# A change to a kernel

A Trainium2 kernel in raw Bass. Each change is traced through the code before it is run; then its result is given, and at the end why.

## The inputs

From the reference program:

~~~python
D_MODEL = 1024
BATCH = 1
SEQ = 512
DEPTH = 1
DEC_BATCH = 8
DEC_SEQ = 8
PAST_LEN = 2048
PAGE_SIZE = 128
ATT_WIDTH = D_MODEL // 2
SSM_WIDTH = D_MODEL - ATT_WIDTH
HEAD_DIM = 64
N_HEADS = ATT_WIDTH // HEAD_DIM
BRANCHES = ((128, 1), (512, 4), (2048, 16))
MAX_WINDOW = 2048
BLK = 128
SSM_GROUP = 16
N_SSM_GROUPS = SSM_WIDTH // SSM_GROUP
SSM_STATE = 64
DT_MIN = 0.001
DT_MAX = 0.1
PEER_HEADS = 8
N_KEYS = 128
N_EXPERTS = N_KEYS * N_KEYS
PEER_TOPK = 16
D_KEY = 256
PEER_BLOCK = 128
PLE_DIM = 256
ALPHA = (2 * DEPTH) ** 0.25
BETA = (8 * DEPTH) ** -0.25
LN_EPS = 1e-5
kernel_name = "hybrid_s5_dilated_peer_decoder_step"
~~~

The reference program's inputs, by name, type and shape:

~~~text
x_prompt: float32 [1, 512, 1024]
x_sample: float32 [8, 8, 1024]
cache_k: float32 [1, 8, 2048, 8, 64]
cache_v: float32 [1, 8, 2048, 8, 64]
state_ssm_re: float32 [1, 8, 32, 64]
state_ssm_im: float32 [1, 8, 32, 64]
p_prompt: float32 [1, 1, 512, 256]
p_sample: float32 [1, 8, 8, 256]
w_in: float32 [1, 1024, 2048]
b_in: float32 [1, 2048]
lam_re: float32 [1, 32, 64]
lam_im: float32 [1, 32, 64]
log_dt: float32 [1, 32]
ssm_b_re: float32 [1, 32, 64, 16]
ssm_b_im: float32 [1, 32, 64, 16]
ssm_c_re: float32 [1, 32, 16, 64]
ssm_c_im: float32 [1, 32, 16, 64]
ssm_d: float32 [1, 32, 16]
w_glu: float32 [1, 512, 512]
b_glu: float32 [1, 512]
g_att_out: float32 [1, 512]
g_ssm_out: float32 [1, 512]
w_out: float32 [1, 1024, 1024]
b_out: float32 [1, 1024]
ln1_g: float32 [1, 1024]
ln1_b: float32 [1, 1024]
w_pq: float32 [1, 1024, 2048]
sub_keys1: float32 [1, 128, 128]
sub_keys2: float32 [1, 128, 128]
peer_u: float32 [1, 16384, 1024]
peer_v: float32 [1, 16384, 1024]
w_ple: float32 [1, 256, 1024]
w_ple_gate: float32 [1, 1024, 1024]
ln2_g: float32 [1, 1024]
ln2_b: float32 [1, 1024]
~~~

## The kernel

This version passes the check below. Parts that the changes do not touch are left out, as marked.

~~~python
from contextlib import ExitStack
import numpy as np
import concourse.bass as bass
from concourse import mybir
F32 = mybir.dt.float32
U32 = mybir.dt.uint32
ALU = mybir.AluOpType
ACT = mybir.ActivationFunctionType
AX = mybir.AxisListType
P = 128
D = 1024
DC = D // P
AW = 512
CT = AW // P
NH, HD = 8, 64
SEQ, NB, NT = 512, 8, 8
ST = NB * NT
TOK = SEQ + ST
QB = SEQ // P
BLOCKS = QB + 1
PAST = 2048
BRANCHES = ((128, 1), (512, 4), (2048, 16))
NG, GC, NS = 32, 16, 64
SJ = NG * NS // P
COLD = (PAST - 512) // 2
NK = COLD + 512
KT = NK // P
SK = NK + ST
PLE = 256
PH, PK = 8, 16
EXP = PH * PK
NKEY = 128
ALPHA = 2.0 ** 0.25
EPS = 1e-5
RING = 8
HALF = RING // 2
PAIR = 2
STEPS = QB * EXP + EXP // 2
# ... lines 39 to 44 stand in the diff
def column(i, at, n):
    return slice(i * RING + at, i * RING + at + n) if isinstance(i, int) else bass.ds(i * RING + at, n)
def block_of(half_turn):
    return half_turn * HALF // EXP
def turns(engine, h0, h1, half_turn):
    if h0 % 2 and h0 < h1:
        half_turn(h0 // 2, 1)
        h0 += 1
    if h1 - h0 >= 4:
        with engine.Fori(h0 // 2, h1 // 2) as i:
            for x in range(2):
                half_turn(i, x)
        h0 = h1 // 2 * 2
    for h in range(h0, h1):
        half_turn(h // 2, h % 2)
def tokens_of(b):
    return b * P, (P if b < QB else ST)
def k_turn(b):
    return 2 * b - (b > 0)
def v_turn(b):
    return 2 * b + 2 - (b == NB - 1)
CACHE_TURNS = sorted([("k", b) for b in range(NB)] + [("v", b) for b in range(NB)],
# ... lines 67 to 120 left out
def build(nc, A):
    ctx = ExitStack()
    with ctx:
        def sb(name, shape, dt=F32):
            return ctx.enter_context(nc.sbuf_tensor(name, shape, dt))
        def sem(name):
            return ctx.enter_context(nc.semaphore(name))
        W = sb("W", [P, 4, 4096])
        R = sb("R", [P, 16384])
        E = sb("E", [P, 19456])
# ... lines 131 to 151 left out
        small = sb("small", [P, 16])
        xT = view(E, 0, DC, TOK)
        mixT = xT
# ... lines 155 to 193 left out
        pbias = view(R, 0, NH, SEQ)
# ... lines 195 to 203 left out
        kcS = [view(R, 5120 * n, CT, NK) for n in range(3)]
        vcS = [view(R, 5120 * n, KT, AW) for n in range(3)]
        rows1 = view(R, 5120 * (v_turn(NB - 1) % 3), 3, D)
        wout = [view(R, 5120 * (k_turn(NB - 1) % 3), DC, 512), view(R, 5120 * (v_turn(NB - 2) % 3), DC, 512)]
        ring = [view(R, 2 * D * ((r + 2) % RING), 2 * D) for r in range(RING)]
        pbuf = view(Wf, 0, 2, SK)
        ptS = view(Wf, 2688, 2, KT * ST + ST)
        atok = view(Wf, 4096, 2, AW)
        qblk = view(Wf, 5120, NB, CT, ST)
        sbias = view(Wf, 7168, NK + NB * ST)
        xs = [view(Wf, 8960 + 1024 * i, SJ, ST) for i in range(2)]
        poolt2 = view(Wf, 11008, SJ, ST)
        oS = view(Wf, 4096, P)
        sq = view(Wf, 8960, CT, TOK)
        sg = [view(Wf, 11264, TOK), view(R, 15360, TOK)]
        Bt = Wf[:, 3 * 4096:4 * 4096].rearrange("p (j x n) -> p j x n", j=SJ, x=2)
        glu = view(Wf, 3 * 4096, CT, 512)
        ple = view(Wf, 2 * 4096, 2, D)
        pT = view(Wf, 2 * 4096 + 2048, 2, TOK)
        sgm = view(Wf, 2 * 4096 + 3200, 512)
        gp = view(Wf, 3 * 4096, 4, D)
        asc = view(Wf, 12032, CT, ST)
        h0 = sb("h0", [P, 2, SJ, NB])
# ... lines 227 to 234 stand in the diff
        in_w_first = sem("in_w_first")
        in_rows1, in_xr = sem("in_rows1"), sem("in_xr")
        in_out = [sem(f"in_out{i}") for i in range(2)]
        in_gate, in_rows2, in_keys = sem("in_gate"), sem("in_rows2"), sem("in_keys")
        in_pq = [sem(f"in_pq{i}") for i in range(4)]
        ysem, outs, kv_left = sem("ysem"), sem("outs"), sem("kv_left")
        os_zero, so_copied, so_turned = sem("os_zero"), sem("so_copied"), sem("so_turned")
        proj_full = sem("proj_full")
        q_done, k_done, v_done, u_done = (sem(n) for n in ("q_done", "k_done", "v_done", "u_done"))
        dve_chain, act_chain, pool_chain = sem("dve_chain"), sem("act_chain"), sem("pool_chain")
        trig_arg, trig_done, exp_done = sem("trig_arg"), sem("trig_done"), sem("exp_done")
        ssm_exp_in = sem("ssm_exp_in")
        tables_done = sem("tables_done")
        sc_full, sc_biased, p_ready, p_turned, pt_ready, o_full, o_normed, inverted = (
            sem(n) for n in ("sc_full", "sc_biased", "p_ready", "p_turned", "pt_ready", "o_full", "o_normed",
                             "inverted"))
        at_full, at_done = sem("at_full"), sem("at_done")
        bu_full, bu_used, hs_ready, y_full, y_used = (
            sem(n) for n in ("bu_full", "bu_used", "hs_ready", "y_full", "y_used"))
        ones_set, qblk_zero, qblk_set = sem("ones_set"), sem("qblk_zero"), sem("qblk_set")
        sbu_full, sbu_used, sx_ready, sy_full, sy_used = (
            sem(n) for n in ("sbu_full", "sbu_used", "sx_ready", "sy_full", "sy_used"))
        ss_full, ss_biased, sp_exp, sp_ready, sp_turned, spt_ready, so_full, so_used = (
            sem(n) for n in ("ss_full", "ss_biased", "sp_exp", "sp_ready", "sp_turned", "spt_ready", "so_full", "so_used"))
        z_ready, glu_full, sig_ready, mixed, sq_full, ssq_ready, rms_root, rms_ready = (
            sem(n) for n in ("z_ready", "glu_full", "sig_ready", "mixed", "sq_full", "ssq_ready", "rms_root", "rms_ready"))
        out_full, out_used, var_ready, ln_root, h_ready = (
# ... lines 262 to 268 stand in the diff
        gx_ready, gexp_done, picked, packed = (sem(n) for n in ("gx_ready", "gexp_done", "picked", "packed"))
        hdup = sem("hdup")
        staged, granted, slot_free, dotted, gelued, weighed, diagonal = (
            sem(n) for n in ("staged", "granted", "slot_free", "dotted", "gelued", "weighed", "diagonal"))
        landed = [sem(f"landed{r}") for r in range(RING)]
        y_var, y_root, y_made = sem("y_var"), sem("y_root"), sem("y_made")
        acc_used = sem("acc_used")
        PROJ = ([("q", c) for c in range(CT)] + [("k", c) for c in range(CT)]
                + [("v", b) for b in range(BLOCKS)] + [("u", c) for c in range(CT)])
        UNITS = [(qb, h) for qb in range(QB) for h in range(NH)]
        block = ctx.enter_context(nc.Block())
        @block.sync
        def _(sp):
            def load(dst, src, s):
                sp.dma_start(dst, src).then_inc(s, 16)
# ... lines 284 to 290 stand in the diff
            load(W[:, PART_SLOT[1], :], A["w_in"][1], in_w[1])
            load(ident[:, :], A["ident"], in_const)
            load(fold[:, :], A["fold"], in_const)
            load(iota[:, :], A["iota"], in_const)
            load(vrow, A["vrow"], in_vrow)
            load(W[:, PART_SLOT[2], :], A["w_in"][2], in_w[2])
            load(Craw, A["Ct"], in_ssm)
            load(h0[:, :, :, :], A["h0"], in_ssm)
            load(W[:, PART_SLOT[3], :], A["w_in"][3], in_w[3])
            load(pbias, A["pbias"], in_pb)
            sp.wait_ge(proj_full, CT)
            load(Bt, A["Bt"], in_Bt)
            sp.wait_ge(v_done, BLOCKS)
            for b in range(BLOCKS):
                t0, n = tokens_of(b)
                sp.dma_start(A["v_out"][t0:t0 + n, :], vS[0:n, b, :]).then_inc(kv_left, 16)
            sp.wait_ge(k_done, CT)
            sp.dma_start(A["k_out"], kT).then_inc(kv_left, 16)
            sp.wait_ge(proj_full, len(PROJ))
            load(sbias[0:ST], A["sbias"], in_sb)
            sp.wait_ge(sc_biased, len(UNITS))
            for n, (kind, b) in enumerate(CACHE_TURNS):
                if n == 1:
                    sp.wait_ge(y_used, 4 * QB)
                if n >= 3:
                    what, b0 = CACHE_TURNS[n - 3]
                    sp.wait_ge(ss_full if what == "k" else so_full, b0 + 1)
                if kind == "k":
                    load(kcS[n % 3], A["kc"][b][:, :, 0:NK], in_cache[n % 3])
                else:
                    load(vcS[n % 3], A["vc"][b][:, 0:KT, :], in_cache[n % 3])
                if n == 5:
                    sp.wait_ge(sbu_full, 2)
                    load(glu, A["glu"], in_glu)
            sp.wait_ge(ss_full, NB)
            load(wout[0], A["w_out"][0].rearrange("p (c n) -> p c n", c=DC), in_out[0])
            sp.wait_ge(so_full, NB - 1)
            load(wout[1], A["w_out"][1].rearrange("p (c n) -> p c n", c=DC), in_out[1])
            sp.wait_ge(glu_full, CT)
            load(W[:, 3, :], A["w_pq"][0], in_pq[0])
# ... lines 331 to 333 left out
            for b in range(BLOCKS):
                t0, n = tokens_of(b)
                load(hS[0:n, b, :], A["x_rows"][t0:t0 + n, :], in_xr)
            load(keysT, A["keysT"], in_keys)
            sp.wait_ge(so_full, NB)
            load(rows1, A["rows1"], in_rows1)
            load(W[:, 0, :], A["w_pq"][1], in_pq[1])
            sp.wait_ge(so_turned, NB)
            load(W[:, 1, :], A["w_pq"][2], in_pq[2])
            sp.wait_ge(sq_full, 1)
            load(W[:, 2, :], A["w_pq"][3], in_pq[3])
            sp.wait_ge(out_full, BLOCKS)
            load(rows2, A["rows2"], in_rows2)
            sp.wait_ge(hs_ready, 4 * QB + 1)
# ... lines 348 to 351 left out
            sp.dma_start(hS[ST:P, QB, :], hS[0:ST, QB, :]).then_inc(hdup, 16)
            sp.wait_ge(picked, 4 * BLOCKS)
            c0 = QB * EXP
# ... lines 355 to 357 left out
            load(W[:, 0, :], A["w_gate"][0], in_gate)
            load(W[:, 1, :], A["w_gate"][1], in_gate)
            load(ple, A["w_ple"], in_gate)
            load(pT, A["pT"], in_gate)
# ... lines 362 to 368 left out
        def _(pool):
            n_link = [0]
            def link(ins):
                n_link[0] += 1
                ins.then_inc(pool_chain, 1)
                pool.wait_ge(pool_chain, n_link[0])
            nc.gpsimd.memset(ones[:, :], 1.0).then_inc(ones_set, 1)
            pool.wait_ge(proj_full, len(PROJ))
            nc.gpsimd.memset(qblk.rearrange("p a b c -> p (a b c)"), 0.0).then_inc(qblk_zero, 1)
            def wide(k, n):
                return sm[:, k, :].unsqueeze(2).broadcast_to([P, SJ, n])
            pool.wait_ge(at_done, QB)
# ... lines 381 to 396 left out
                tt(u1[:, 0], pr, wide(0, NB), ALU.mult)
                tt(u1[:, 1], pi, wide(1, NB), ALU.mult)
                tt(u2[:, 0], pi, wide(0, NB), ALU.mult)
                link(tt(u2[:, 1], pr, wide(1, NB), ALU.mult))
                tt(vr[:, :, :, t], vr[:, :, :, t], u1[:, 0], ALU.add)
                link(tt(vi[:, :, :, t], vi[:, :, :, t], u2[:, 0], ALU.add))
                tt(vr[:, :, :, t], vr[:, :, :, t], u1[:, 1], ALU.subtract)
                link(tt(vi[:, :, :, t], vi[:, :, :, t], u2[:, 1], ALU.add))
            nc.gpsimd.tensor_copy(xs_last[0], vr[:, :, :, NT - 1])
            nc.gpsimd.tensor_copy(xs_last[1], vi[:, :, :, NT - 1]).then_inc(sx_ready, 1)
            pool.wait_ge(out_full, BLOCKS)
            with pool.Fori(0, STEPS // RING) as i:
                for half in range(2):
                    pool.wait_ge(staged, 2 * i + half + 1)
                    for s in range(HALF):
                        r = half * HALF + s
                        pool.wait_ge(slot_free, i * RING + (r + 1))
                        pool.sem_inc(granted, 1)
                        pool.indirect_dma_start(
                            ring[r], None, A["uv"],
                            bass.IndirectOffsetOnAxis(ap=stage[:, half, s:s + 1], axis=0),
                        ).then_inc(landed[r], 16)
# ... lines 419 to 425 stand in the diff
            for n, (kind, c) in enumerate(PROJ):
                part = "qkvu".index(kind)
                if n == 0:
                    pe.wait_ge(in_w_first, 16)
                elif n == 1:
                    pe.wait_ge(in_w[0], 16)
                elif c == 0:
                    pe.wait_ge(in_w[part], 16)
                if n >= 2:
                    wait_used(n - 2)
                a = bank[:, 2 * (n % 2), :]
                w = W[:, PART_SLOT[part], :].rearrange("p (c n) -> p c n", c=DC)
                if kind == "v":
                    t0, m = tokens_of(c)
                    for k in range(DC):
# ... lines 441 to 446 stand in the diff
                last.then_inc(proj_full, 1)
            def scores(i):
                qb, h = UNITS[i]
                p0, c = 64 * (h % 2), h // 2
                if i >= 2:
                    pe.wait_ge(sc_biased, i - 1)
                mm(bank[:, i % 2, 0:P * (qb + 1)], qT[p0:p0 + 64, c, qb * P:qb * P + P],
                   kT[p0:p0 + 64, c, 0:P * (qb + 1)], start=True, stop=True).then_inc(sc_full, 1)
            def turn_probs(i):
                qb, _ = UNITS[i]
                pe.wait_ge(p_ready, i + 1)
                if i >= 2:
                    pe.wait_ge(pt_ready, i - 1)
                for k in range(qb + 1):
                    last = nc.tensor.transpose(bank[:, 2 + i % 2, k * P:k * P + P],
                                               pbuf[:, i % 2, k * P:k * P + P], ident[:, :])
                last.then_inc(p_turned, 1)
            def values(i):
                qb, h = UNITS[i]
                pe.wait_ge(pt_ready, i + 1)
                if i >= 1:
                    pe.wait_ge(o_normed, i)
                o = bank[:, 4, 0:HD]
                for k in range(qb + 1):
                    last = mm(o, ptS[:, i % 2, k * P:k * P + P], vS[:, k, h * HD:h * HD + HD],
                              start=(k == 0), stop=(k == qb))
                last.then_inc(o_full, 1)
            def turn_att(qb):
                pe.wait_ge(o_normed, NH * (qb + 1))
                pe.wait_ge(y_used, 4 * (qb + 1))
                for c in range(CT):
                    last = nc.tensor.transpose(bank[:, 5, c * P:c * P + P],
                                               atok[:, qb % 2, c * P:c * P + P], ident[:, :])
                last.then_inc(at_full, 1)
            def ssm_in(n):
# ... lines 482 to 484 left out
                for x in range(2):
                    for j in range(4):
                        last = mm(bank[:, 6 + x, j * P:j * P + P], Bt[:, 4 * q + j, x, :],
                                  uT[:, q, b * P:b * P + P], start=True, stop=True)
                last.then_inc(bu_full, 1)
            def ssm_out(n):
                q = n % 4
                pe.wait_ge(hs_ready, n + 1)
                if n >= 1:
                    pe.wait_ge(y_used, n)
                if n >= 4 and n % 4 == 0:
                    pe.wait_ge(at_done, n // 4)
                for j in range(4):
                    t = 4 * q + j
                    for x, c in enumerate((Csc[:, t, 0, :], Cneg[:, t, :], Csc[:, t, 1, :], Csc[:, t, 1, :])):
                        last = mm(bank[32 * j:32 * j + 32, 5, 0:P], c, turned[n % 2][x][:, j, :],
                                  start=(x == 0), stop=(x == 3), skip_group_check=True)
                last.then_inc(y_full, 1)
            pe.wait_ge(q_done, CT)
            pe.wait_ge(k_done, CT)
            pe.wait_ge(v_done, BLOCKS)
            pe.wait_ge(u_done, CT)
            pe.wait_ge(in_const, 16 * 3)
            pe.wait_ge(in_Bt, 16)
# ... lines 509 to 527 stand in the diff
                else:
                    pe.wait_ge(sbu_used, 1)
                for j in range(SJ):
                    last = mm(bankf[:, 6 * 512 + j * ST:6 * 512 + (j + 1) * ST], Bt[:, j, x, :],
                              uT[:, j // 4, SEQ:TOK], start=True, stop=True)
                last.then_inc(sbu_full, 1)
            def s_scores(b):
                n = k_turn(b)
                keys = kcS[n % 3]
                pe.wait_ge(in_cache[n % 3], 16 * (n // 3 + 1))
                if b >= 1:
                    pe.wait_ge(ss_biased, b)
# ... lines 540 to 547 stand in the diff
                last.then_inc(ss_full, 1)
            def s_turn(b):
                pe.wait_ge(sp_ready, b + 1)
                if b >= 1:
                    pe.wait_ge(spt_ready, b)
                for k in range(KT + 1):
                    m = P if k < KT else ST
                    last = nc.tensor.transpose(bankf[0:m, 3 * 512 + k * ST:3 * 512 + (k + 1) * ST],
                                               pbuf[0:ST, b % 2, k * P:k * P + m], ident[0:ST, 0:ST])
                last.then_inc(sp_turned, 1)
            def s_values(b):
                n = v_turn(b)
                rows = vcS[n % 3]
                pe.wait_ge(spt_ready, b + 1)
                pe.wait_ge(in_cache[n % 3], 16 * (n // 3 + 1))
                if b >= 1:
                    pe.wait_ge(so_used, b)
                for c in range(CT):
                    o = bank[32 * c:32 * c + 16, 5, 0:P]
                    for k in range(KT + 1):
                        pt = ptS[:, b % 2, k * ST + 16 * c:k * ST + 16 * c + 16]
                        if k < KT:
                            mm(o, pt, rows[:, k, c * P:c * P + P], start=(k == 0), stop=False, skip_group_check=True)
                        else:
                            last = mm(o, pt[0:ST], vS[0:ST, QB, c * P:c * P + P], start=False, stop=True,
                                      skip_group_check=True)
                last.then_inc(so_full, 1)
            def s_turn_out(b):
                pe.wait_ge(so_copied, b + 1)
                nc.tensor.transpose(bank[:, 5, P:2 * P], oS, ident[:, :]).then_inc(so_turned, 1)
            def s_ssm_out():
                pe.wait_ge(sx_ready, 1)
                pe.wait_ge(sbu_used, 2)
                for j in range(SJ):
                    p0 = 32 * (j % 4)
                    for x in range(2):
                        last = mm(bank[p0:p0 + 32, 6, (j // 4) * ST:(j // 4 + 1) * ST], Craw[:, j, x, :],
                                  xs[x][:, j, :], start=(x == 0), stop=(x == 1), skip_group_check=True)
                last.then_inc(sy_full, 1)
            def glu_tile(c):
                if c == 0:
                    pe.wait_ge(in_glu, 16)
                    pe.wait_ge(z_ready, 1)
                else:
                    pe.wait_ge(sig_ready, c)
                for x in range(2):
                    for k in range(CT):
# ... lines 595 to 605 stand in the diff
                if b >= 1:
                    s_turn_out(b - 1)
                if b + 1 < NB:
                    s_scores(b + 1)
                if b == SSM_OUT_AT:
                    s_ssm_out()
                if b in GLU_BEFORE:
                    glu_tile(GLU_BEFORE[b])
                s_values(b)
                if b in GLU_AFTER:
                    glu_tile(GLU_AFTER[b])
            s_turn_out(NB - 1)
            pe.wait_ge(mixed, CT)
            pe.wait_ge(ones_set, 1)
            for b in range(BLOCKS):
                t0, m = tokens_of(b)
                for c in range(CT):
                    mm(bank[0:m, 7, b:b + 1], sq[:, c, t0:t0 + m], ones[:, 0:1], start=(c == 0), stop=(c == CT - 1))
            def project(b):
                t0, m = tokens_of(b)
                for half in range(2):
                    if b == 0:
                        pe.wait_ge(in_out[half], 16)
                    for part in range(2):
                        for k in range(CT):
                            last = mm(bank[0:m, OUT_BANK[b] + 2 * part + half, :],
# ... lines 632 to 652 left out
            def gate(b, half):
# ... lines 654 to 656 left out
                for k in range(2):
                    mm(bank[0:m, to + 1, :], pT[:, k, t0:t0 + m], ple[:, k, half * 512:half * 512 + 512],
                       start=(k == 0), stop=(k == 1))
                w = W[:, half, :].rearrange("p (c n) -> p c n", c=DC)
                for k in range(DC):
                    last = mm(bank[0:m, to, :], hT[:, k, 0:m], w[:, k, :], start=(k == 0), stop=(k == DC - 1))
# ... lines 663 to 665 left out
            def ask(b, c):
# ... lines 667 to 675 left out
                for j in range(4):
                    for k in range(DC):
                        last = mm(bank[:, (2, 0)[c % 2], j * P:j * P + m], w[:, k, j * P:j * P + P],
                                  hT[:, k, 0:m], start=(k == 0), stop=(k == DC - 1))
                last.then_inc(pq_full, 1)
            def match(b, c):
# ... lines 682 to 686 left out
                for j in range(4):
                    last = mm(bank[0:m, (3, 1)[c % 2], j * P:j * P + P], qpT[:, c % 2, j * P:j * P + m],
                              keysT[:, j % 2, :], start=True, stop=True)
                last.then_inc(s_full, 1)
            def experts(h0, h1):
                b = block_of(h0)
                _, m = tokens_of(b)
                acc = bankf[0:m, (4 + 2 * (b % 2)) * 512:(6 + 2 * (b % 2)) * 512]
                if h0 * HALF == b * EXP:
                    if b >= 2:
                        pe.wait_ge(acc_used, b - 1)
                    for half in range(2):
                        mm(acc[:, half * 512:half * 512 + 512], alpha_id[0:m, 0:m],
                           hS[0:m, b, half * 512:half * 512 + 512], start=True, stop=False, skip_group_check=True)
                def half_turn(i, x):
                    for r in range(HALF * x, HALF * x + HALF):
                        pe.wait_ge(diagonal, i * RING + (r + 1))
                        for half in range(2):
                            last = mm(acc[:, half * 512:half * 512 + 512], diag[:, r, 0:m],
# ... lines 706 to 709 left out
            pe.wait_ge(at_done, QB)
# ... lines 711 to 713 left out
            for c in range(CT):
                last = mm(bank[0:ST, 7, 8:9], asc[:, c, :], ones[:, 0:1], start=(c == 0), stop=(c == CT - 1))
# ... lines 716 to 746 left out
        def _(act):
            f = nc.scalar.activation
            n_link = [0]
            def link(ins):
                n_link[0] += 1
                ins.then_inc(act_chain, 1)
                act.wait_ge(act_chain, n_link[0])
            act.wait_ge(in_lam, 16)
# ... lines 755 to 759 left out
            act.wait_ge(in_cols, 16)
            for n, (kind, c) in enumerate(PROJ):
                if kind in "ku":
                    act.wait_ge(proj_full, n + 1)
                    dst, col = (kT, 4 + c) if kind == "k" else (uT, 8 + c)
                    f(dst[:, c, :].rearrange("p (x t) -> p x t", x=2), bank[:, 2 * (n % 2):2 * (n % 2) + 2, 0:WIDE],
# ... lines 766 to 768 left out
            for c in range(CT):
                for e in range(2):
                    last = nc.scalar.copy(
                        qblk[64 * e:64 * e + 64, :, c, (2 * c + e) * NT:(2 * c + e + 1) * NT],
                        qT[64 * e:64 * e + 64, c, SEQ:TOK].rearrange("p (b t) -> p b t", t=NT))
            last.then_inc(qblk_set, 1)
            def exps(i):
                qb, _ = UNITS[i]
                n = P * (qb + 1)
                act.wait_ge(sc_biased, i + 1)
                f(pbuf[:, i % 2, 0:n], pbuf[:, i % 2, 0:n], ACT.Exp, bias=small[:, i % 2:i % 2 + 1],
                  accum_out=small[:, 4 + i % 4:5 + i % 4]).then_inc(p_ready, 1)
            def copy_pt(i):
                qb, _ = UNITS[i]
                n = P * (qb + 1)
                act.wait_ge(p_turned, i + 1)
                if i >= 2:
                    act.wait_ge(o_full, i - 1)
                nc.scalar.copy(ptS[:, i % 2, 0:n], bank[:, 2 + i % 2, 0:n]).then_inc(pt_ready, 1)
            def norm_out(i):
                qb, h = UNITS[i]
                act.wait_ge(o_full, i + 1)
                act.wait_ge(inverted, i + 1)
                if h == 0 and qb >= 2:
                    act.wait_ge(at_done, qb - 1)
                f(atok[:, qb % 2, h * HD:h * HD + HD], bank[:, 4, 0:HD], ACT.Copy,
                  scale=small[:, 12 + i % 4:13 + i % 4]).then_inc(o_normed, 1)
            def att_out(qb):
                act.wait_ge(o_normed, NH * (qb + 1))
                link(f(asc.rearrange("p a b -> p (a b)"), atok[:, qb % 2, 0:CT * ST], ACT.Square,
                       accum_out=small[:, 8 + 2 * (qb % 2):9 + 2 * (qb % 2)]))
                f(asc.rearrange("p a b -> p (a b)"), atok[:, qb % 2, CT * ST:AW], ACT.Square,
                  accum_out=small[:, 9 + 2 * (qb % 2):10 + 2 * (qb % 2)])
                act.wait_ge(at_full, qb + 1)
                for c in range(CT):
# ... lines 804 to 820 stand in the diff
                act.wait_ge(ss_biased, b + 1)
                f(pbuf[0:ST, b % 2, :], pbuf[0:ST, b % 2, :], ACT.Exp, bias=small[0:ST, b % 2:b % 2 + 1],
                  accum_out=small[0:ST, 4 + b % 2:5 + b % 2]).then_inc(sp_exp, 1)
            def s_copy(b):
                act.wait_ge(sp_turned, b + 1)
                if b >= 2:
                    act.wait_ge(so_full, b - 1)
                nc.scalar.copy(ptS[:, b % 2, 0:KT * ST], bankf[:, 3 * 512:3 * 512 + KT * ST])
                nc.scalar.copy(ptS[0:ST, b % 2, KT * ST:(KT + 1) * ST],
                               bankf[0:ST, 3 * 512 + KT * ST:3 * 512 + (KT + 1) * ST]).then_inc(spt_ready, 1)
            def s_copy_out(b):
                act.wait_ge(so_full, b + 1)
                if b == 0:
                    act.wait_ge(os_zero, 1)
                else:
                    act.wait_ge(so_turned, b)
                for c in range(CT):
                    last = nc.scalar.copy(oS[32 * c:32 * c + 16], bank[32 * c:32 * c + 16, 5, 0:P])
                last.then_inc(so_copied, 1)
            def z_gelu():
                act.wait_ge(sy_used, 1)
                z = zT.rearrange("p a b -> p (a b)")
                f(z, z, ACT.Gelu_apprx_tanh).then_inc(z_ready, 1)
            def glu_gate(c):
                act.wait_ge(glu_full, c + 1)
                if c >= 2:
# ... lines 847 to 853 stand in the diff
                s_copy(b)
                if b - 1 in GLU_AFTER:
                    glu_gate(GLU_AFTER[b - 1])
                if b + 1 < NB:
                    s_exp(b + 1)
                if b == SSM_OUT_AT:
                    z_gelu()
                if b in GLU_BEFORE:
                    glu_gate(GLU_BEFORE[b])
            s_copy_out(NB - 1)
            def copy_ht(b, n):
                _, m = tokens_of(b)
                act.wait_ge(ht_full, n + 1)
                if 1 <= n <= BLOCKS:
                    act.wait_ge(pq_full, 4 * n)
                elif n > BLOCKS:
                    act.wait_ge(gate_full, 2 * (n - BLOCKS))
                src = bank[:, 0:2, :].rearrange("p a (b t) -> p (a b) t", b=4)
                nc.scalar.copy(hT[:, :, 0:m], src[:, :, 0:m]).then_inc(ht_ready, 1)
            def gate_turn(b):
                copy_ht(b, BLOCKS + b)
            def gate_out(b, half):
# ... lines 876 to 905 left out
            def experts(h0, h1):
                b = block_of(h0)
                _, m = tokens_of(b)
                sel = ident if b < QB else fold
                if (h1 + 1) * HALF < QB * EXP:
# ... lines 911 to 959 left out
        def _(dve):
# ... lines 961 to 964 left out
            def link(ins):
                n_link[0] += 1
                ins.then_inc(dve_chain, 1)
                dve.wait_ge(dve_chain, n_link[0])
# ... lines 969 to 974 left out
            dve.wait_ge(in_lam, 16)
# ... lines 976 to 1004 left out
            def q_done_job(c):
                n = PROJ.index(("q", c))
                dve.wait_ge(proj_full, n + 1)
                tsc(qT[:, c, :].rearrange("p (x t) -> p x t", x=2), bank[:, 2 * (n % 2):2 * (n % 2) + 2, 0:WIDE],
                    cols[:, c:c + 1], HD ** -0.5, ALU.add, ALU.mult).then_inc(q_done, 1)
            dve.wait_ge(in_cols, 16)
            for c in range(CT):
                q_done_job(c)
            dve.wait_ge(in_ssm, 16 * 2)
# ... lines 1014 to 1033 left out
            dve.wait_ge(in_vrow, 16)
# ... lines 1035 to 1049 left out
            nc.vector.memset(small[:, :], 0.0)
# ... lines 1051 to 1054 left out
            def add_bias(i):
                qb, h = UNITS[i]
# ... lines 1057 to 1060 left out
                link(nc.vector.tensor_tensor_reduce(
                    pbuf[:, i % 2, 0:m], bank[:, i % 2, 0:m], pbias[:, h, SEQ - m:SEQ], 1.0, NEG,
                    ALU.add, ALU.max, small[:, 2 + i % 2:3 + i % 2]))
                tsc(small[:, i % 2:i % 2 + 1], small[:, 2 + i % 2:3 + i % 2], -1.0, None, ALU.mult).then_inc(sc_biased, 1)
            def invert(i):
                dve.wait_ge(p_ready, i + 1)
                nc.vector.reciprocal(small[:, 12 + i % 4:13 + i % 4], small[:, 4 + i % 4:5 + i % 4]).then_inc(
                    inverted, 1)
            def keep_squares(qb):
                dve.wait_ge(at_done, qb + 1)
                tt(ssq[:, 0, qb:qb + 1], small[:, 8 + 2 * (qb % 2):9 + 2 * (qb % 2)],
                   small[:, 9 + 2 * (qb % 2):10 + 2 * (qb % 2)], ALU.add)
            def flat(x):
                return x.rearrange("p a b -> p (a b)")
            def scan(n):
# ... lines 1076 to 1108 left out
                tt(p_ic, t2, c_, ALU.mult).then_inc(hs_ready, 1)
            def carry(n):
                b, q = divmod(n, 4)
                j = slice(4 * q, 4 * q + 4)
                p_rc, p_is, p_rs, p_ic = (x[:, :, P - 1] for x in turned[n % 2])
                dve.wait_ge(hs_ready, n + 1)
                hl, hi = sm[:, 7, j], sm[:, 8, j]
                tt(hl, p_rc, p_is, ALU.subtract)
                link(tt(hi, p_rs, p_ic, ALU.add))
                k = 0 if b < QB - 1 else 10
                o = 16 if b < QB - 1 else 14
                tt(sm[:, 18, j], hl, sm[:, k, j], ALU.mult)
                tt(sm[:, 19, j], hi, sm[:, k + 1, j], ALU.mult)
                tt(sm[:, 12, j], hl, sm[:, k + 1, j], ALU.mult)
                link(tt(sm[:, 13, j], hi, sm[:, k, j], ALU.mult))
                tt(sm[:, o, j], sm[:, 18, j], sm[:, 19, j], ALU.subtract)
                mark(tt(sm[:, o + 1, j], sm[:, 12, j], sm[:, 13, j], ALU.add))
            def skip_term(n):
                b, q = divmod(n, 4)
                dve.wait_ge(y_full, n + 1)
                stt(zT[:, q, b * P:b * P + P], uT[:, q, b * P:b * P + P], cols[:, 24 + q:25 + q],
                    bank[:, 5, 0:P], ALU.mult, ALU.add).then_inc(y_used, 1)
# ... lines 1131 to 1162 stand in the diff
                link(nc.vector.reciprocal(small[0:ST, 12:13], small[0:ST, 4 + b % 2:5 + b % 2]))
                tsc(pbuf[0:ST, b % 2, :], pbuf[0:ST, b % 2, :], small[0:ST, 12:13], None, ALU.mult).then_inc(sp_ready, 1)
            def s_out(b):
                dve.wait_ge(so_turned, b + 1)
                for e in range(2):
                    src = bank[64 * e:64 * e + 64, 5, P:2 * P].rearrange("p (c g) -> p c g", c=CT)
                    last = nc.vector.tensor_copy(
                        mixT[64 * e:64 * e + 64, 0:CT, SEQ + b * NT:SEQ + (b + 1) * NT],
                        src[:, :, e * NT:(e + 1) * NT])
                last.then_inc(so_used, 1)
            def s_skip_term():
                dve.wait_ge(sy_full, 1)
                for q in range(CT):
                    last = stt(zT[:, q, SEQ:TOK], uT[:, q, SEQ:TOK], cols[:, 24 + q:25 + q],
                               bank[:, 6, q * ST:(q + 1) * ST], ALU.mult, ALU.add)
                last.then_inc(sy_used, 1)
            def glu_product(c):
                dve.wait_ge(sig_ready, c + 1)
                link(tt(sg[c % 2], sg[c % 2], zT[:, c, :], ALU.mult))
                tt(sq[:, c, :], sg[c % 2], sg[c % 2], ALU.mult)
                tsc(mixT[:, CT + c, :], sg[c % 2], cols[:, 20 + c:21 + c], None, ALU.mult).then_inc(mixed, 1)
            dve.wait_ge(in_sb, 16)
            s_bias(0)
            s_norm(0)
            for b in range(NB):
                if b >= 1:
                    s_out(b - 1)
                if b - 1 in GLU_AFTER:
                    glu_product(GLU_AFTER[b - 1])
                if b + 1 < NB:
                    s_bias(b + 1)
                    s_norm(b + 1)
                if b == SSM_OUT_AT:
                    s_skip_term()
                if b in GLU_BEFORE:
                    glu_product(GLU_BEFORE[b])
            s_out(NB - 1)
            dve.wait_ge(so_used, NB)
            tt(asc, mixT[:, 0:CT, SEQ:TOK], mixT[:, 0:CT, SEQ:TOK], ALU.mult).then_inc(asc_ready, 1)
            dve.wait_ge(asc_ready, 1)
            for c in range(CT):
                last = tsc(mixT[:, c, SEQ:TOK], mixT[:, c, SEQ:TOK], cols[:, 16 + c:17 + c], None, ALU.mult)
            last.then_inc(mixed, 1)
            dve.wait_ge(sq_full, 1)
            nc.vector.tensor_copy(ssq[:, 1, 0:QB], bank[:, 7, 0:QB])
            nc.vector.tensor_copy(ssq[0:ST, 1, QB:BLOCKS], bank[0:ST, 7, QB:BLOCKS])
            link(nc.vector.tensor_copy(ssq[0:ST, 0, QB:BLOCKS], bank[0:ST, 7, 8:9]))
# ... lines 1210 to 1212 left out
            def best16(v, i, x, m):
                link(nc.vector.max(v[:, 0:8], x))
                nc.vector.max_index(i[:, 0:8], v[:, 0:8], x)
                link(nc.vector.match_replace(sw[0:m, 0:x.shape[1]], v[:, 0:8], x, NEG))
# ... lines 1217 to 1239 left out
            def resolve(b, c):
# ... lines 1241 to 1247 left out
                for x in range(2):
# ... lines 1249 to 1253 left out
                    link(nc.vector.tensor_reduce(e12[0:m, x, :], oh[0:m], AX.X, ALU.add))
                link(stt(efl[0:m], e12[0:m, 0, :], float(NKEY), e12[0:m, 1, :], ALU.mult, ALU.add))
                dve.wait_ge(gexp_done, n + 1)
                link(nc.vector.tensor_reduce(gsm[0:m], gx[0:m], AX.X, ALU.add))
                link(nc.vector.reciprocal(gsm[0:m], gsm[0:m]))
                if b < QB or c < 2:
# ... lines 1260 to 1269 left out
            def residual(b):
# ... lines 1271 to 1274 left out
                link(stt(hS[0:m, b, :], bankf[0:m, o:o + D], ssq[0:m, 0, b:b + 1], hS[0:m, b, :], ALU.mult, ALU.add))
                stt(hS[0:m, b, :], bankf[0:m, o + D:o + 2 * D], ssq[0:m, 1, b:b + 1], hS[0:m, b, :],
# ... lines 1277 to 1302 left out
            def experts(h0, h1):
                b = block_of(h0)
                if h0 * HALF == QB * EXP:
# ... lines 1306 to 1321 left out
            def sum_of(b):
                _, m = tokens_of(b)
                dve.wait_ge(slot_free, RING + (EXP * (b + 1) if b < QB else STEPS))
                return bankf[0:m, (4 + 2 * (b % 2)) * 512:(6 + 2 * (b % 2)) * 512]
# ... lines 1326 to 1370 left out
def layouts(i):
# ... lines 1372 to 1376 left out
    a = {"x_rows": x, "xT": x.T.reshape(DC, P, TOK).transpose(1, 0, 2),
# ... lines 1378 to 1412 left out
    slopes = 2.0 ** (-8.0 * np.arange(1, NH + 1) / NH)
# ... lines 1414 to 1416 left out
    cache_d = PAST + t[:, None] - order[None, :NK]
    own = t[:, None] - t[None, :]
    sb = np.full((NH, NT, NK + NB * ST), -1.0e30, np.float32)
    for h, s in enumerate(slopes):
        sb[h, :, :NK] = bias_of(cache_d, s)
        for b in range(NB):
            sb[h, :, NK + b * ST + b * NT:NK + b * ST + (b + 1) * NT] = bias_of(own, s)
    a["sbias"] = sb.reshape(ST, -1)
# ... lines 1425 to 1428 left out
def kernel(**inputs):
# ... lines 1430 to 1433 left out
    A = {n: nc.dram_tensor("d_" + n, v.shape, mybir.dt.from_np(v.dtype), kind="ExternalInput").ap() for n, v in arrays.items()}
    made = {"y": (TOK, D), "k_out": (P, CT, TOK), "v_out": (TOK, AW), "stp_out": (P, 2, SJ), "sts_out": (P, 2, SJ, NB)}
    for n, shape in made.items():
        A[n] = nc.dram_tensor("d_" + n, shape, F32, kind="ExternalOutput").ap()
# ... lines 1438 to 1444 left out
    return (y[:SEQ].reshape(1, SEQ, D), y[SEQ:].reshape(NB, NT, D),
            k[:SEQ].reshape(1, 1, SEQ, NH, HD), v[:SEQ].reshape(1, 1, SEQ, NH, HD),
            stp[0], stp[1],
            k[SEQ:].reshape(1, NB, NT, NH, HD), v[SEQ:].reshape(1, NB, NT, NH, HD),
            sts[0], sts[1])
~~~

## The check

Each version is built for the chip and then run in the instruction-level simulator with its race detector on. The run must end, and the outputs must be finite and agree with the reference within bounds. A version can fail by a data race, a semaphore race, a deadlock, NaN or inf, wrong values, a read of memory that it has not written, or a refusal by the build. The simulator fills memory that was never written with NaN and refuses most reads of bytes that still belong to an earlier tile. The race detector takes semaphore waits and drains, with what follows from them, as order. Queue order serves between TensorE's matmuls and transposes, except in the row-tile case below; on another engine it does not order a compute instruction's write after an earlier compute instruction's read, whatever the distance. It also counts as data races, when nothing orders them, two engines on one PSUM bank and 32-partition quadrant, reads included; two matmuls from different row tiles of one tiling mode into one bank and quadrant; and two Pool instructions in which different Q7 cores both read or both write the same 16 partitions, the cores being counted from each operand's start partition. A wait on an engine's compute instruction covers its earlier compute instructions. Most reads of SBUF or PSUM bytes last written under another tensor's name are refused, padding included.

## Change 1, to the kernel above

~~~diff
--- before.py
+++ after.py
@@ -39,6 +39,7 @@
 TWO_PI = 2.0 * np.pi
 TP_HI = 6.28125
 TP_LO = TWO_PI - TP_HI
+FIRST_BANKS = 1024
 WIDE = TOK // 2
 ROUND = 1.5 * 2.0 ** 23
 NEG = -3.0e38
@@ -227,8 +228,9 @@
         xs_last = [h0[:, c] for c in range(2)]
         bank = ctx.enter_context(nc.psum_tensor("bank", [P, 8, 512], F32))
         bankf = bank[:, :, :].rearrange("p a b -> p (a b)")
-        in_x, in_lam, in_cols, in_const, in_ssm, in_pb, in_vrow = (
-            sem(n) for n in ("in_x", "in_lam", "in_cols", "in_const", "in_ssm", "in_pb", "in_vrow"))
+        in_x = [sem("in_x0"), sem("in_x1")]
+        in_lam, in_cols, in_const, in_ssm, in_pb, in_vrow = (
+            sem(n) for n in ("in_lam", "in_cols", "in_const", "in_ssm", "in_pb", "in_vrow"))
         in_w = [sem(f"in_w{i}") for i in range(4)]
         in_Bt, in_sb, in_glu = sem("in_Bt"), sem("in_sb"), sem("in_glu")
         in_cache = [sem(f"in_cache{i}") for i in range(3)]
@@ -262,7 +264,7 @@
             sem(n) for n in ("out_full", "out_used", "var_ready", "ln_root", "h_ready"))
         ht_full, ht_ready, gate_full, gate_sig, gate_used = (
             sem(n) for n in ("ht_full", "ht_ready", "gate_full", "gate_sig", "gate_used"))
-        cneg_set = sem("cneg_set")
+        cneg_set, ss_first = sem("cneg_set"), sem("ss_first")
         alpha_set, asc_ready = sem("alpha_set"), sem("asc_ready")
         pq_full, pq_ready, s_full, s_ready, s_used = (
             sem(n) for n in ("pq_full", "pq_ready", "s_full", "s_ready", "s_used"))
@@ -284,7 +286,8 @@
             def columns(w, c0, c1):
                 return w.rearrange("p (c n) -> p c n", c=DC)[:, :, c0:c1]
             load(columns(W[:, PART_SLOT[0], :], 0, P), columns(A["w_in"][0], 0, P), in_w_first)
-            load(xT, A["xT"], in_x)
+            for x in range(2):
+                load(xT[:, :, x * WIDE:(x + 1) * WIDE], A["xT"][:, :, x * WIDE:(x + 1) * WIDE], in_x[x])
             load(lam[:, :, :], A["lam"], in_lam)
             load(cols[:, :], A["cols"], in_cols)
             load(columns(W[:, PART_SLOT[0], :], P, 512), columns(A["w_in"][0], P, 512), in_w[0])
@@ -419,7 +422,6 @@
         @block.tensor
         def _(pe):
             mm = nc.tensor.matmul
-            pe.wait_ge(in_x, 16)
             def wait_used(n):
                 kind, c = PROJ[n]
                 pe.wait_ge({"q": q_done, "k": k_done, "v": v_done, "u": u_done}[kind], c + 1)
@@ -441,6 +443,8 @@
                         last = mm(a[0:m], xT[:, k, t0:t0 + m], w[:, k, :], start=(k == 0), stop=(k == DC - 1))
                 else:
                     for x in range(2):
+                        if n == 0:
+                            pe.wait_ge(in_x[x], 16)
                         for k in range(DC):
                             last = mm(bank[:, 2 * (n % 2) + x, 0:WIDE], w[:, k, c * P:c * P + P],
                                       xT[:, k, x * WIDE:(x + 1) * WIDE], start=(k == 0), stop=(k == DC - 1))
@@ -509,19 +513,19 @@
             pe.wait_ge(cneg_set, 1)
             scores(0)
             ssm_in(0)
-            for i in range(len(UNITS) + 2):
+            for i in range(len(UNITS) + 3):
                 if i + 1 < len(UNITS):
                     scores(i + 1)
                 if i < len(UNITS):
                     turn_probs(i)
                 if 1 <= i <= len(UNITS):
                     values(i - 1)
-                if i % 2 == 0 and i // 2 + 1 < 4 * QB:
+                if i % 2 == 1 and i // 2 + 1 < 4 * QB:
                     ssm_in(i // 2 + 1)
-                if i % 2 == 0 and 1 <= i // 2 <= 4 * QB:
+                if i % 2 == 1 and 1 <= i // 2 <= 4 * QB:
                     ssm_out(i // 2 - 1)
-                if i >= 2 and (i - 1) % NH == 0:
-                    turn_att((i - 1) // NH - 1)
+                if i > 2 and (i - 2) % NH == 0:
+                    turn_att((i - 2) // NH - 1)
             def s_ssm_in(x):
                 if x == 0:
                     pe.wait_ge(y_used, 4 * QB)
@@ -540,8 +544,10 @@
                 for n0 in range(0, NK, 512):
                     n1 = min(n0 + 512, NK)
                     for c in range(CT):
-                        mm(bankf[0:ST, n0:n1], qblk[:, b, c, :], keys[:, c, n0:n1],
-                           start=(c == 0), stop=(c == CT - 1))
+                        last = mm(bankf[0:ST, n0:n1], qblk[:, b, c, :], keys[:, c, n0:n1],
+                                  start=(c == 0), stop=(c == CT - 1))
+                    if n1 == FIRST_BANKS:
+                        last.then_inc(ss_first, 1)
                 for c in range(CT):
                     last = mm(bankf[0:ST, NK:SK], qblk[:, b, c, :], kT[:, c, SEQ:TOK],
                               start=(c == 0), stop=(c == CT - 1))
@@ -595,11 +601,11 @@
                         last = mm(bank[:, 6 + x, 0:WIDE], glu[:, k, c * P:c * P + P],
                                   zT[:, k, x * WIDE:(x + 1) * WIDE], start=(k == 0), stop=(k == CT - 1))
                 last.then_inc(glu_full, 1)
-            s_ssm_in(0)
             pe.wait_ge(qblk_set, 1)
             pe.wait_ge(sc_biased, len(UNITS))
             pe.wait_ge(pt_ready, len(UNITS))
             s_scores(0)
+            s_ssm_in(0)
             s_ssm_in(1)
             for b in range(NB):
                 s_turn(b)
@@ -804,17 +810,17 @@
                     last = f(mixT[:, c, qb * P:qb * P + P], bank[:, 5, c * P:c * P + P], ACT.Copy,
                              scale=cols[:, 16 + c:17 + c])
                 last.then_inc(at_done, 1)
-            for i in range(len(UNITS) + 2):
+            for i in range(len(UNITS) + 3):
                 if i < len(UNITS):
                     exps(i)
-                if i >= 2:
+                if 2 <= i < len(UNITS) + 2:
                     norm_out(i - 2)
                 if 1 <= i <= len(UNITS):
                     copy_pt(i - 1)
-                if i >= 2 and (i - 1) % NH == 0:
-                    att_out((i - 1) // NH - 1)
+                if i > 2 and (i - 2) % NH == 0:
+                    att_out((i - 2) // NH - 1)
             act.wait_ge(o_full, len(UNITS))
-            for x in range(2):
+            def copy_ssm_in(x):
                 act.wait_ge(sbu_full, x + 1)
                 nc.scalar.copy(xs[x].rearrange("p a b -> p (a b)"), bankf[:, 6 * 512:8 * 512]).then_inc(sbu_used, 1)
             def s_exp(b):
@@ -847,7 +853,9 @@
                     act.wait_ge(mixed, c - 1)
                 f(sg[c % 2].rearrange("p (x t) -> p x t", x=2), bank[:, 6:8, 0:WIDE], ACT.Sigmoid,
                   bias=cols[:, 12 + c:13 + c]).then_inc(sig_ready, 1)
+            copy_ssm_in(0)
             s_exp(0)
+            copy_ssm_in(1)
             for b in range(NB):
                 if b >= 1:
                     s_copy_out(b - 1)
@@ -1131,32 +1139,36 @@
             dve.wait_ge(in_pb, 16)
             dve.wait_ge(u_done, CT)
             tsc(Cneg, Csc[:, :, 0, :], -1.0, None, ALU.mult).then_inc(cneg_set, 1)
-            for i in range(len(UNITS) + 2):
+            for i in range(len(UNITS) + 3):
                 if i < len(UNITS):
                     add_bias(i)
                 if 1 <= i <= len(UNITS):
                     invert(i - 1)
-                if i % 2 == 0 and i // 2 < 4 * QB:
+                if i % 2 == 1 and i // 2 < 4 * QB:
                     scan(i // 2)
-                if i % 2 == 1 and i // 2 < 4 * QB:
-                    carry(i // 2)
-                if i % 2 == 1 and i // 2 >= 1:
-                    skip_term(i // 2 - 1)
+                if i % 2 == 0 and 1 <= i // 2 <= 4 * QB:
+                    carry(i // 2 - 1)
+                if i % 2 == 0 and i // 2 >= 2:
+                    skip_term(i // 2 - 2)
                 if i >= 4 and (i - 3) % NH == 0:
                     keep_squares((i - 3) // NH - 1)
             keep_squares(QB - 1)
             nc.vector.tensor_copy(sm[:, 9, :], sm[:, 0, :]).then_inc(hs_ready, 1)
             def s_bias(b):
-                dve.wait_ge(ss_full, b + 1)
+                dve.wait_ge(ss_first, b + 1)
                 if b >= 2:
                     dve.wait_ge(sp_turned, b - 1)
                 nc.vector.tensor_tensor_reduce(
-                    pbuf[0:ST, b % 2, 0:NK], bankf[0:ST, 0:NK], sbias[0:ST, 0:NK], 1.0, NEG,
-                    ALU.add, ALU.max, small[0:ST, 8:9])
+                    pbuf[0:ST, b % 2, 0:FIRST_BANKS], bankf[0:ST, 0:FIRST_BANKS], sbias[0:ST, 0:FIRST_BANKS],
+                    1.0, NEG, ALU.add, ALU.max, small[0:ST, 8:9])
+                dve.wait_ge(ss_full, b + 1)
+                nc.vector.tensor_tensor_reduce(
+                    pbuf[0:ST, b % 2, FIRST_BANKS:NK], bankf[0:ST, FIRST_BANKS:NK], sbias[0:ST, FIRST_BANKS:NK],
+                    1.0, NEG, ALU.add, ALU.max, small[0:ST, 10:11])
                 link(nc.vector.tensor_tensor_reduce(
                     pbuf[0:ST, b % 2, NK:SK], bankf[0:ST, NK:SK], sbias[0:ST, NK + b * ST:NK + (b + 1) * ST], 1.0, NEG,
                     ALU.add, ALU.max, small[0:ST, 9:10]))
-                link(tt(small[0:ST, 8:9], small[0:ST, 8:9], small[0:ST, 9:10], ALU.max))
+                link(nc.vector.tensor_reduce(small[0:ST, 8:9], small[0:ST, 8:11], AX.X, ALU.max))
                 tsc(small[0:ST, b % 2:b % 2 + 1], small[0:ST, 8:9], -1.0, None, ALU.mult).then_inc(ss_biased, 1)
             def s_norm(b):
                 dve.wait_ge(sp_exp, b + 1)
~~~

### Trace

1. The hunks, in order.
- `FIRST_BANKS = 1024`: a column split of the sample scores, the end of PSUM bank 1.
- `in_x` becomes two semaphores.
- New semaphore `ss_first`.
- The `xT` load becomes two DMAs, columns 0:288 and 288:576 (`WIDE` = 288).
- PE's opening `in_x` wait is removed; per-half waits appear at `n == 0`.
- PE prompt loop: 35 trips; `ssm_in` and `ssm_out` on odd trips; `turn_att` one trip later (banks 5, 6, 7).
- `s_scores`: `ss_first` increments after chunk 512:1024.
- `s_ssm_in(0)` moves behind `s_scores(0)`.
- ACT prompt loop: 35 trips, `att_out` one trip later; the `xs` copies become `copy_ssm_in`, placed around `s_exp(0)`.
- DVE prompt loop: `scan`, `carry` and `skip_term` one trip later.
- `s_bias`: three reduces, `small` columns 8, 10, 9, then an in-place `tensor_reduce` over 8:11.

2. The `xT` halves. `PROJ[0]` is `("q", 0)`, so the else branch runs and `pe.wait_ge(in_x[x], 16)` precedes each half's matmuls. Each DMA has its own semaphore and a contiguous last run of 1152 bytes. All later PE reads of `xT` follow both waits. The writes to `mixT` (the same view) come after `at_full`, which PE raises after both waits.

3. PE schedule, i = 0..34.
- `ssm_in(n)`: i = 2n−1, n = 1..15, with `ssm_in(0)` before the loop.
- `ssm_out(n)`: i = 2n+3, n = 0..15, last at i = 33.
- `turn_att(qb)`: i = 8qb+10, so 10, 18, 26, 34.
DVE: `scan(n)` at 2n+1, `carry(n)` at 2n+2 (last at 32), `skip_term(n)` at 2n+4 (last at 34). `keep_squares` runs at 11, 19, 27, then `keep_squares(3)` after the loop.
ACT: `norm_out(j)` at j+2 (last j = 31 at 33), `att_out(qb)` at 8qb+10.
All counts are complete: `y_full` and `y_used` reach 16, `at_done` reaches 4.

4. Can the shifted loops deadlock?
- PE trip 3, `ssm_out(0)` waits `hs_ready` 1: `scan(0)` at DVE trip 1.
- `ssm_out(n)` waits `y_used` n: `skip_term(n−1)` at DVE trip 2n+2, after `add_bias(2n+2)`, whose scores PE issues at trip 2n+1. It is met.
- `turn_att(0)` at PE trip 10 waits `y_used` 4: `skip_term(3)` at DVE trip 10, which needs `ssm_out(3)` (PE trip 9), `add_bias(10)` (scores at PE trip 9) and `invert(9)` (`exps(9)`). It also waits `o_normed` 8: `norm_out(7)` at ACT trip 9.
- `att_out(0)` at ACT trip 10 follows `copy_pt(9)` and `norm_out(8)`, fed by PE trip 9, and waits `at_full` 1. PE trip 10 first runs `turn_probs(10)` (`exps(10)`, ahead of `att_out`) and `values(9)` (`pt_ready` 10, `o_normed` 9), all ahead of the ACT block point.
- `ssm_out(4)` at PE trip 11 waits `at_done` 1 from ACT trip 10.
- Last trip: `turn_att(3)` waits `y_used` 16 from DVE trip 34, which needs only `ssm_out(15)` at PE trip 33.
The SSM chain keeps its former internal order, one trip later throughout. The waits inside `ssm_in` and `scan` are left out. No printed wait forms a cycle.

5. Bank 5. PE order is `ssm_out(3)` (9), `turn_att(0)` (10), `ssm_out(4)` (11). `y_used` 4 places the transposes after DVE's read; `at_done` 1 places `ssm_out(4)` after ACT's read. The bank is guarded on both sides.

6. `atok` and `small` 8:12. At ACT trip 10 `norm_out(8)` writes `atok[:, 1]` while `att_out(0)` reads slot 0. `norm_out(16)` at trip 18 waits `at_done` 1 before it rewrites slot 0. Is `keep_squares(0)` (DVE trip 11, reads columns 8, 9) ordered before `att_out(2)` (ACT trip 26) rewrites them? `exps(26)` waits `sc_biased` 27, a later DVE compute instruction, and a wait on an engine's compute instruction covers its earlier compute instructions. `small` 12+i%4 and 4+i%4 keep their trips.

7. `s_scores(0)` now precedes `s_ssm_in(0)`, so it loses the `y_used` 16 wait; `turn_att(3)` already waited for `y_used` 16. With NK = 768+512 = 1280 and SK = 1344 the chunks are 0:512, 512:1024, 1024:1280, so banks 0 to 2 are written. `sc_biased` 32 and `pt_ready` 32 precede them and cover the earlier readers. `n1 == 1024` holds once per b, so `ss_first` counts b+1. The cache load for n = 0 waits only `sc_biased`.

8. Early DVE read. After `ss_first` b+1, DVE reads banks 0 and 1 while PE writes 1024:1344, all in bank 2. The banks differ. The two later reduces read bank 2 behind `dve.wait_ge(ss_full, b + 1)`. `s_scores(b+1)` waits `ss_biased` b+1, raised after all three reduces. `s_turn` uses bank 3.

9. Does the first reduce, now without `ss_full`, lose order on its outputs? It writes `pbuf[0:ST, b % 2, 0:1024]`. For b = 0, PE's `pt_ready` 32 wait covers the prompt's last transposes and passes on through `ss_first`. For b = 1 the same holds. For b ≥ 2, `sp_turned` b−1 is waited. Its accumulator write to `small` column 8 follows the previous `tsc` read: PE waited `ss_biased` b before the matmuls behind `ss_first`.

10. New write to `small[0:ST, 10:11]`. The last prompt users are `att_out(3)` (writes 10, 11) and `keep_squares(3)`, which waits `at_done` 4 and then reads 10 and 11 on DVE. Queue order does not order a DVE write after that read. What does? The `tensor_copy` behind it raises `hs_ready` to 17, and the only printed wait for 17 is on SP, far later. The new write waits `ss_full` 1. PE's waits before the matmuls of `s_scores(0)` include `y_used` 16 (`skip_term(15)`, trip 34, before `keep_squares(3)`), `o_normed` 32, `sc_biased` 32, `qblk_set`, `pt_ready`, `in_cache[0]`. None follows `keep_squares(3)`. The first `link` in `s_bias(0)` comes after the third reduce, too late. `dve.wait_ge(in_sb, 16)` depends on a load issued after `proj_full`. The former code wrote only columns 8 and 9, whose last reader `keep_squares(2)` was covered by `sc_biased` 32. No printed line between the loop and `s_bias(0)` adds a DVE self-wait; the definition of `tt` is left out, and some of its printed uses are wrapped in `link` where order is needed, so it is taken as a plain instruction. The read of column 10 and the later write are unordered.

11. Remaining places. The `tensor_reduce` reads 8:11 after the `link` that covers all three reduces, and writes column 8, part of its own input, within one instruction on fp32 SBUF operands. `copy_ssm_in(0)` waits `sbu_full` 1, then `s_exp(0)` waits `ss_biased` 1, then `copy_ssm_in(1)`; PE's `s_ssm_in(1)` waits `sbu_used` 1 and `s_turn(0)` waits `sp_ready` 1, which needs `s_exp(0)`. That chain resolves without a cycle.

12. Weighing. The loop shifts, bank use and semaphore counts close on printed waits. One finding stays open: in `s_bias(0)` the second reduce writes `small[0:64, 10]` after `keep_squares(3)` read it, on the same engine, with no wait between that covers the read. It arises on every schedule. The forecast is a data race.

Verdict before the run: it fails with a data race (chance of passing: 14 in 100).

### Result

The version failed with a data race.

~~~text
RaceCondition: Single-core race (core 0)
WRITE(small) without proper synchronization with prior op READ(small) which is DVE instruction #619, but this WRITE is only synchronized with DVE instructions through #618.
Prior Instruction I-9022 : DVE TensorTensor wait:S[at_done]>=4 out=[dt.float32@ssq_set+3:[[10, 128], [1, 1]]] in=[dt.float32@small_set+10:[[16, 128], [1, 1]], dt.float32@small_set+11:[[16, 128], [1, 1]]] op=AluOpType.add 
Current Instruction I-9028 : DVE TENSOR_TENSOR_REDUCE_ADD_MAX wait:S[ss_full]>=1 out=[dt.float32@W_set+1024:[[16384, 64], [1, 256]], dt.float32@small_set+10:[[16, 64], [1, 1]]] in=[dt.float32@bank_set+1024:[[4096, 64], [1, 256]], dt.float32@W_set+8192:[[16384, 64], [1, 256]], -300000000000000000000000000000000000000, 1] isa_opcode=174 verify=True op_name=TENSOR_TENSOR_REDUCE_ADD_MAX rd1_en=True subdim=0 shape=CustomDveShape.TTSS imm2=0.0 row=1 perf_max=0 stateful=False 
~~~

## Trying a fix

Step 10 found it: DVE #619 is the addition in `keep_squares(QB - 1)`, reading `small` 10 and 11; the second reduce writes 10, ordered only through #618. A DVE wait for `hs_ready` 17, raised by the following `tensor_copy`, covers that read and keeps the split.

~~~diff
--- before.py
+++ after.py
@@ -1155,4 +1155,5 @@
             keep_squares(QB - 1)
             nc.vector.tensor_copy(sm[:, 9, :], sm[:, 0, :]).then_inc(hs_ready, 1)
+            dve.wait_ge(hs_ready, 4 * QB + 1)
             def s_bias(b):
                 dve.wait_ge(ss_first, b + 1)
~~~

Sixteen scans and the `tensor_copy` bring `hs_ready` to 17, so the wait needs only DVE instructions ahead of it and cannot deadlock. It covers the column 10 read before any `s_bias` write; later writes to that column follow `link`. Remaining risk: a fault the first one hid in the in-place `tensor_reduce`, or in a left-out line affected by the reordered `s_ssm_in`. Printed waits cover the banks, so passing is likely. Chance of passing: 88 in 100.

The patched version passed the check.

The run confirms that waiting for `hs_ready` 17 removes the reported race and that no second fault shows; the patched version was not run on a chip. The patch cures the fault by real order and undoes no hunk. DVE now also waits for the `tensor_copy` before `s_bias(0)` starts, a little more than the read needs. No printed line needs the same mending.

## Why change 1 failed

The deciding rule comes from the check's statement: outside TensorE, queue order does not order a compute instruction's write after an earlier compute instruction's read, whatever the distance.

`keep_squares(3)` stood in the earlier kernel too, but the reduces of its `s_bias` accumulated into columns 8 and 9, whose last prompt reader `keep_squares(2)`, at trip 27, was covered by PE's `sc_biased` 32 wait.

Likely only the checker objects (not run on a chip): the Trainium skill's "PSUM — Partial Sum Buffer" calls the VectorE queue strict FIFO, and two DVE instructions lie between the read and the write.

The trace in hindsight. Step 10 decided it and named the reported pair.

False or incomplete words, none affecting the outcome:
- Step 4, "after `add_bias(2n+2)`": for n = 15 there is none; the last is `add_bias(31)`.
- Step 7, "waits only `sc_biased`": SP has also passed `proj_full` 17, `v_done` 5 and `k_done` 4.
- Step 8, "`s_turn` uses bank 3", leaves out bank 4: its 11 transposes of 64 columns start at column 1536 and end at 2240, so they use banks 3 and 4.
- Step 10, "wrote only columns 8 and 9": the former `s_bias` also wrote column `b % 2`.

Step 4 rested on left-out waits in `ssm_in` and `scan`; the patched version keeps those loops, so they end in the simulator. Step 10 guessed that `tt` carries no self-wait; the message, synchronised only through #618, confirms it. The trace named no second fault, and the run of the patched version showed none.

To carry over. When a change gives an instruction a new scratch column in a shared tile such as `small`, find that column's last reader on each engine, the writing engine included. Then check that a semaphore wait or a drain before the write covers, directly or through other waits, each such reader or, where the reader is a compute instruction, a later compute instruction of its engine.
